# A change to a kernel

A Trainium2 kernel in raw Bass. Each change is traced through the code before it is run; then its result is given, and at the end why.

## The inputs

From the reference program:

~~~python
D_MODEL = 1024
BATCH = 1
SEQ = 256
DEPTH = 2
DEC_BATCH = 8
DEC_SEQ = 16
PAST_LEN = 128
CHUNK = 64
N_META = 16
MIX_WIDTH = D_MODEL
ATTN_WIDTH = MIX_WIDTH // 2
POOL_WIDTH = MIX_WIDTH - ATTN_WIDTH
HEAD_DIM = 64
N_HEADS = ATTN_WIDTH // (2 * HEAD_DIM)
POOL_WINDOWS = (2, 4, 8, 16)
N_POOL_GROUPS = len(POOL_WINDOWS)
POOL_GROUP_WIDTH = POOL_WIDTH // N_POOL_GROUPS
POOL_STATE = max(POOL_WINDOWS) - 1
IN_COLS = 3 * ATTN_WIDTH + POOL_WIDTH
N_EXPERTS = 16
N_EXPERT_GROUPS = 4
EXPERTS_PER_GROUP = N_EXPERTS // N_EXPERT_GROUPS
TOP_K = 2
D_EXPERT = D_MODEL // 2
Q_BLOCK = 128
ALPHA = (2 * DEPTH) ** 0.25
BETA = (8 * DEPTH) ** -0.25
LN_EPS = 1e-5
kernel_name = 'hybrid_stream_diffattn_pool_grouped_moe'
_drawn_inputs = setup_inputs
def setup_inputs(seed: int = 0) -> dict:
    key = jax.random.key(seed)
    ks = jax.random.split(key, 24)
    f32 = jnp.float32
    def nrm(k, shape, scale):
        return jax.random.normal(k, shape, f32) * scale
    v_col_scale = jnp.ones((IN_COLS,), f32).at[2 * ATTN_WIDTH:3 * ATTN_WIDTH].set(BETA)
    return {
        'x_prompt': nrm(ks[0], (BATCH, SEQ, D_MODEL), 1.0),
        'x_sample': nrm(ks[1], (DEC_BATCH, DEC_SEQ, D_MODEL), 1.0),
        'cache_k': nrm(ks[2], (DEPTH, DEC_BATCH, PAST_LEN, N_HEADS, 2 * HEAD_DIM), 1.0),
        'cache_v': nrm(ks[3], (DEPTH, DEC_BATCH, PAST_LEN, N_HEADS, 2 * HEAD_DIM), BETA),
        'state_pool': nrm(ks[4], (DEPTH, DEC_BATCH, POOL_STATE, POOL_WIDTH), 1.0),
        'meta_tokens': nrm(ks[5], (N_META, D_MODEL), 1.0),
        'ln_in_g': 1.0 + nrm(ks[6], (D_MODEL,), 0.05),
        'ln_in_b': nrm(ks[7], (D_MODEL,), 0.02),
        'w_in': nrm(ks[8], (DEPTH, D_MODEL, IN_COLS), D_MODEL ** -0.5) * v_col_scale,
        'lambda_qk': nrm(ks[9], (DEPTH, 4, HEAD_DIM), 0.1),
        'subln_w': 1.0 + nrm(ks[10], (DEPTH, 2 * HEAD_DIM), 0.05),
        'w_pool': nrm(ks[11], (DEPTH, N_POOL_GROUPS, POOL_GROUP_WIDTH, POOL_GROUP_WIDTH), POOL_GROUP_WIDTH ** -0.5),
        'pool_scale': 1.0 + nrm(ks[12], (DEPTH, POOL_WIDTH), 0.1),
        'w_out': nrm(ks[13], (DEPTH, MIX_WIDTH, D_MODEL), MIX_WIDTH ** -0.5 * BETA),
        'ln1_g': 1.0 + nrm(ks[14], (DEPTH, D_MODEL), 0.05),
        'ln1_b': nrm(ks[15], (DEPTH, D_MODEL), 0.02),
        'router_w': nrm(ks[16], (D_MODEL, N_EXPERTS), D_MODEL ** -0.5),
        'router_b': nrm(ks[17], (N_EXPERTS,), 0.01),
        'w_gate': nrm(ks[18], (DEPTH, N_EXPERTS, D_MODEL, D_EXPERT), D_MODEL ** -0.5),
        'w_up': nrm(ks[19], (DEPTH, N_EXPERTS, D_MODEL, D_EXPERT), D_MODEL ** -0.5),
        'w_down': nrm(ks[20], (DEPTH, N_EXPERTS, D_EXPERT, D_MODEL), D_EXPERT ** -0.5 * BETA),
        'ln2_g': 1.0 + nrm(ks[21], (DEPTH, D_MODEL), 0.05),
        'ln2_b': nrm(ks[22], (DEPTH, D_MODEL), 0.02),
    }
def setup_inputs(seed=0):
    import zlib
    import numpy as np
    out = dict(_drawn_inputs(seed))
    spreads = {}
    factors = {}
    for name, (base, spread) in spreads.items():
        noise = np.random.default_rng([zlib.crc32(name.encode()), seed]).standard_normal(out[name].shape)
        drawn = base * np.exp(spread * noise) if base else spread * noise
        out[name] = __import__('jax').numpy.asarray(drawn.astype(out[name].dtype))
    for name, factor in factors.items():
        out[name] = (out[name] * factor).astype(out[name].dtype)
    return out
~~~

## The kernel

This version passes the check below. Parts that the changes do not touch are left out, as marked.

~~~python
from contextlib import ExitStack
import numpy as np
import concourse.bass as bass
from concourse import mybir
F32 = mybir.dt.float32
F32R = mybir.dt.float32r
I32 = mybir.dt.int32
U32 = mybir.dt.uint32
ALU = mybir.AluOpType
ACT = mybir.ActivationFunctionType
X = mybir.AxisListType.X
DEPTH, D, NMETA, SEQ, DB, DS, PAST = 2, 1024, 16, 256, 8, 16, 128
P = 128
KT = D // P
# ... lines 15 to 20 stand in the diff
NE, NG, EPG = 16, 4, 4
DE = 512
ALPHA = float((2 * DEPTH) ** 0.25)
EPS = 1e-5
STATE = 15
WINDOWS = (2, 4, 8, 16)
SLOTS = 6
CH = 4096
GROUP = (3, 2, 1, 0)
# ... lines 30 to 36 left out
NORMS = 4
C_ID, C_LN, C_HALF, C_EARLY = 0, 128, 128 + 16 * NORMS, 130 + 16 * NORMS
C_TRI = C_EARLY
# ... lines 40 to 42 left out
C_SUB, C_SCALE, C_RW, C_RB, C_END = (C_POOL + n for n in (64, 66, 74, 202, 218))
def columns(v):
    return v.reshape(-1, P).T
def table(inputs):
# ... lines 47 to 53 left out
    scale = np.asarray(inputs["pool_scale"]).reshape(DEPTH, NG, P)[:, list(GROUP)]
# ... lines 55 to 86 left out
def tiles_of(l):
    return range(4) if l + 1 < DEPTH else range(3)
# ... lines 89 to 101 left out
CHUNK_ORDER = [m for j in range(-1, 11) for m in CHUNKS_AT[j]]
# ... lines 103 to 126 left out
def program(nc, t, o):
    ctx = ExitStack()
    with ctx:
        start = {}
        def sb(name, shape, dt=F32):
            out = ctx.enter_context(nc.sbuf_tensor(name, shape, dt))
            start[name] = nc.sbuf_base - 4 * int(np.prod(shape[1:]))
            return out
        def rounded(name, base, first, n):
            return nc.alloc_sbuf_tensor_at(name, [P, n], F32R, offset=start[base] + 4 * first)
        def sem(name):
            return ctx.enter_context(nc.semaphore(name))
# ... lines 139 to 145 stand in the diff
        N = sb("N", [P, 4885])
        DD = sb("DD", [P, 4 * NTOK])
        qz = sb("qz", [P, HEADS, DB // 2, 2, 2 * DS])
        wpool = sb("wpool", [P, 4, P])
        cols = sb("cols", [P, DEPTH])
        lam = sb("lam", [P, 8])
        stats = sb("stats", [P, 4, 16])
        gates = sb("gates", [P, 4, 2])
        idx = sb("idx", [P, 2, NE], U32)
        more_rounds = sb("more_rounds", [1, 1], I32)
        ident, tri, ones = (CT[:, c:c + P] for c in (C_ID, C_TRI, C_ONE))
        qT, kT = (QK[:, HEADS * NTOK * i:HEADS * NTOK * (i + 1)].rearrange("p (h n) -> p h n", h=HEADS)
# ... lines 158 to 165 left out
        V = M[:, 4416:6464].rearrange("p (t n) -> p t n", t=4)
# ... lines 167 to 195 left out
        counts = N[:, 0:16]
        seat0 = N[:, 788:1300].rearrange("p (t s) -> p t s", t=4)
        where8 = sb("where8", [P, 8], U32)
        rwg, rwb = sb("rwg", [P, KT, NE]), sb("rwb", [P, KT, NE])
        rw_sum, rw_all = sb("rw_sum", [P, 2, NE]), sb("rw_all", [P, 2, NE])
        offset, lgt, mean_rstd = sb("offset", [P, NE]), sb("lgt", [P, NE]), sb("mean_rstd", [P, 4])
        rw = CT[:, C_RW:C_RW + KT * NE].rearrange("p (k e) -> p k e", k=KT)
        rb_ = CT[:, C_RB:C_RB + NE]
        xg = [M[:, 1024 * i:1024 * i + 1024] for i in range(2)]
        x_hi = [rounded(f"x_hi{i}", "M", 2048 + 1024 * i, 1024) for i in range(2)]
        x_lo = [rounded("x_lo0", "N", 3840, 1024), rounded("x_lo1", "DD", 0, 1024)]
        w_hi = [rounded(f"w_hi{i}", buf, at, SUB) for i, (buf, at) in
# ... lines 208 to 219 stand in the diff
        h_hi_end, h_lo_end = rounded("h_hi_end", "M", 2048, 512), rounded("h_lo_end", "M", 2560, 512)
        ob = [M[:, 4096 + 1024 * i:5120 + 1024 * i] for i in range(2)]
        hid = M[:, 6144:6656]
        gb = M[:, 4160:6208].rearrange("p (k n) -> p k n", k=2)
        gb_two = M[:, 0:2048].rearrange("p (k n) -> p k n", k=2)
        END = DEPTH - 1
        seat_gate = N[:, 400:416]
        at_two = N[:, 416:432].rearrange("p (t k e) -> p t k e", t=4, k=2)
        at_end = N[:, 432:440].rearrange("p (t e) -> p t e", t=4)
        spread = rounded("spread", "N", 440, 2 * NTOK)[:, :].rearrange("p (e n) -> p e n", e=2)
        seat_end = [N[:, 1300 + 512 * e:1812 + 512 * e].rearrange("p (t s) -> p t s", t=4) for e in range(2)]
        ob_hi = [rounded(f"ob_hi{i}", "M", 4096 + 1024 * i, 1024) for i in range(2)]
# ... lines 232 to 234 left out
        TURN_BANKS = [(4, 7), (2, 3), (5, 6), (1, 1)]
# ... lines 236 to 246 left out
        early_in, consts_in, lq_in, gb_in = sem("early_in"), sem("consts_in"), sem("lq_in"), sem("gb_in")
# ... lines 248 to 251 left out
        ln_var, ln_rstd, z_done, h_done = sem("ln_var"), sem("ln_rstd"), sem("z_done"), sem("h_done")
# ... lines 253 to 256 left out
        ft_lo = [sem(f"ft_lo{l}") for l in range(DEPTH)]
        proj_ps, proj_sb, qz_done = sem("proj_ps"), sem("proj_sb"), sem("qz_done")
# ... lines 259 to 280 left out
        h_scaled, mean_done = sem("h_scaled"), sem("mean_done")
        zeros_set, ys_zero = sem("zeros_set"), sem("ys_zero")
        share_ps, share_in = sem("share_ps"), sem("share_in")
        end_hi, h_turned, first_kept = sem("end_hi"), sem("h_turned"), sem("first_kept")
        half_end, end_lo = sem("half_end"), sem("end_lo")
        y_in = [sem(f"y_in{i}") for i in range(4)]
        comb = sem("combined")
        y_out = sem("y_out")
        rank_moved = sem("rank_moved")
        last_mean = sem("last_mean")
        seat0_done, shared = sem("seat0_done"), sem("shared")
        xt_half_ps, xt_half_hi, xt_half_lo = sem("xt_half_ps"), sem("xt_half_hi"), sem("xt_half_lo")
# ... lines 293 to 298 stand in the diff
        OUT_SLOT = (0, 2)
        DENSE = [2, 1, 2, 1, 0, 0]
        def dense_use(s, l, rb):
            return DENSE[s] * l + PAIRS * rb
        def round_use(s, l, rb, r):
            return DENSE[s] * (l + 1) + PAIRS * (rb + r)
        def w_chunk(m):
            h, c = m // 4, m % 4
            lo = w_lo[:, h * CH:(h + 1) * CH]
            return (a.rearrange("p (k n) -> p k n", k=KT)[:, :, c * P:(c + 1) * P] for a in (ring[:, h, :], lo))
        def first_column(l, m):
            return NMETA if m % 4 == Q_ and l + 1 == DEPTH else 0
        def wp(n):
            return wp_hi[n % 4][:, :].rearrange("p (k e) -> p k e", k=KT)
# ... lines 313 to 328 left out
        def xo(what):
            k, c = XO[what]
            hi = XOq[:, k, c] if what == "heads01" else XOhi[:, k, c]
# ... lines 332 to 335 left out
        def xo_rows(k, j):
            c = slice(TC[j], TC[j] + TN[j])
            lo = OTlo[:, k, c] if k < HEADS else D4lo[:, k - HEADS, c]
# ... lines 339 to 343 left out
        def order(q):
            return (0, 1, 3, 2) if q == 0 else tuple(tiles_of((q - 1) // 2))
        def ln_count(q, n):
            return sum(len(order(p)) for p in range(q)) + n + 1
# ... lines 348 to 352 left out
        LN2 = [2, 4]
        TURNED = [0, 4, 8, 8]
        DVE_TURNS = 4
        def sum_count(l, n):
            return sum(len(order(LN2[m])) for m in range(l)) + n + 1
# ... lines 358 to 363 left out
        def turn_rows(n, half, rows):
            at = turn_at(n, 4 * half)
# ... lines 366 to 372 left out
        def _(sp):
            def load(s, view):
                n = view.shape[-1]
                sp.dma_start(ring[:, s, :].rearrange("p (k n) -> p k n", n=n), view).then_inc(landed[s], 16)
# ... lines 377 to 427 left out
            sp.dma_start(H[:, 0, :], t["x_prompt"][0, 0:P, :]).then_inc(x_in[0], 16)
            sp.dma_start(H[:, 1, :], t["x_prompt"][0, P:2 * P, :]).then_inc(x_in[1], 16)
            sp.dma_start(H[0:NMETA, 3, :], t["meta_tokens"]).then_inc(x_in[3], 16)
            sp.dma_start(H[:, 2, :], t["x_sample"].rearrange("b t n -> (b t) n")).then_inc(x_in[2], 16)
            for l in range(DEPTH):
# ... lines 433 to 435 left out
                for s in (1, 3, 2) if l > 0 else range(4):
                    load_in(l, s, more if l > 0 else 0, rb)
                    if l == 0 and s == 0:
                        for k, row in ((0, t["ln_in_g"]), (1, t["ln_in_b"])):
                            sp.dma_start(gb[:, k, :], row.partition_broadcast(P)).then_inc(gb_in, 16)
# ... lines 441 to 443 left out
                        sp.dma_start(CT[:, C_EARLY:C_END], t["table"][:, C_EARLY:C_END]).then_inc(consts_in, 16)
                for half, s in enumerate(OUT_SLOT):
                    sp.wait_ge(proj_ps, 16 * l + 1 + max(POS[4 * s + c] for c in range(4)))
                    load(s, t["w_out"][l, :, 512 * half:512 * half + 512].rearrange("(k p) n -> p k n", p=P))
                    if l == 0:
                        if half == 0:
                            sp.wait_ge(zeros_set, 1)
                        sp.dma_start(ys[half][0:768, :].rearrange("(a p) n -> p a n", p=64),
                                     zeros.unsqueeze(1).broadcast_to([64, 12, D])).then_inc(ys_zero, 16)
                        sp.dma_start(ys[half][768:2 * NTOK, :], zeros[0:32]).then_inc(ys_zero, 16)
# ... lines 454 to 466 left out
                for k, row in ((0, t["ln2_g"][l]), (1, t["ln2_b"][l])):
                    sp.dma_start(gb_two[:, k, :], row.partition_broadcast(P)).then_inc(gb_in, 16)
            for j in tiles_of(DEPTH - 1):
                dst = o["y_prompt"][0, P * j:P * (j + 1), :] if j < 2 else o["y_sample"].rearrange("b t n -> (b t) n")
                sp.wait_ge(h_done, ln_count(LN2[-1], j))
                sp.dma_start(dst, H[:, j, :]).then_inc(y_out, 16)
            sp.wait_ge(y_out, 48)
        @block.tensor
        def _(pe):
            def chunk(s, use):
                pe.wait_ge(landed[s], 16 * (use + 1))
            def turn_z(n):
# ... lines 479 to 483 left out
                for ks in (range(DVE_TURNS), range(DVE_TURNS, KT)):
                    for k in ks:
                        bank, at = turned_at(0, n, k)
# ... lines 487 to 489 left out
            def turn_sum(l, n):
# ... lines 491 to 494 left out
                pe.wait_ge(hx_act, TURNED[q] + n)
                for ks in (range(DVE_TURNS), range(DVE_TURNS, KT)):
                    for k in ks:
                        bank, at = turned_at(q, n, k)
                        mm = pe.transpose(PS[:, bank, at:at + TN[j]], H[0:TN[j], j, k * P:(k + 1) * P],
                                          ident[0:TN[j], 0:TN[j]])
# ... lines 501 to 513 stand in the diff
                pe.wait_ge(hx_dve, TURNED[q] + n + 1)
                pe.wait_ge(hx_act, TURNED[q] + n + 1)
                if n >= 1:
                    pe.wait_ge(ex_done, 4 * l + n)
                for k in range(KT):
                    mm = pe.matmul(PS[0:TN[j], 4, 0:NE], FT[:, k, TC[j]:TC[j] + TN[j]], rwg[:, k, :], start=(k == 0),
                                   stop=(k == KT - 1))
# ... lines 521 to 561 left out
            def term(n, a, b, c, start=False, stop=False):
                for k in range(KT):
                    mm = pe.matmul(PS[:, n % 2, c], a[:, k, :], b[:, k, c], start=(start and k == 0),
                                   stop=(stop and k == KT - 1))
                return mm
            def first_two(l):
                if l > 0:
# ... lines 569 to 574 stand in the diff
                early, late, whole = slice(0, TC[2]), slice(TC[2], NTOK), slice(0, NTOK)
                hi = [wp(n) for n in range(2)]
                lo = [list(w_chunk(CHUNK_ORDER[n]))[1] for n in range(2)]
                pe.wait_ge(ft_hi, 4 * l + 3)
                pe.wait_ge(wp_hi_done, 16 * l + 1)
                term(0, hi[0], FThi, early, start=True)
                pe.wait_ge(wp_lo_done, 16 * l + 1)
                term(0, lo[0], FThi, early)
                pe.wait_ge(ft_lo[l], 3)
                term(0, hi[0], FTlo, early, stop=True)
                pe.wait_ge(wp_hi_done, 16 * l + 2)
                pe.wait_ge(ft_hi, 4 * l + 4)
                term(1, hi[1], FThi, whole, start=True)
                pe.wait_ge(wp_lo_done, 16 * l + 2)
                term(1, lo[1], FThi, whole)
                term(0, hi[0], FThi, late, start=True)
                term(0, lo[0], FThi, late)
                pe.wait_ge(ft_lo[l], 4)
                term(0, hi[0], FTlo, late, stop=True).then_inc(proj_ps, 1)
                term(1, hi[1], FTlo, whole, stop=True).then_inc(proj_ps, 1)
            def proj(l, m):
# ... lines 596 to 607 stand in the diff
                pe.wait_ge(state_in, 16 * (l + 1))
                for g in range(4):
                    mm = pe.transpose(PS[:, bank, g * 120:(g + 1) * 120], spin[0:120, g * P:(g + 1) * P],
                                      ident[0:120, 0:120])
                mm.then_inc(task_ps, 1)
            def rows_turned(l, kind, h):
                bank = task_bank(l, TASK[l][kind, h])
                c, src = {"v": (V_, vT), "u": (U_, D4[:, h, :])}[kind]
                pe.wait_ge(proj_sb, 16 * l + POS[chunk_of(c, h)] + 1)
                for y, x in enumerate((1, 2) if kind == "u" else range(4)):
                    mm = pe.transpose(PS[0:TN[x], bank, y * P:(y + 1) * P], src[:, TC[x]:TC[x] + TN[x]], ident)
                mm.then_inc(task_ps, 1)
            def pooled(l, g):
# ... lines 621 to 628 left out
                pe.matmul(PS[:, bank, 0:NTOK], wpool[:, g, :], D4[:, g, :], start=True, stop=True).then_inc(task_ps, 1)
            def scores(l, i):
# ... lines 631 to 633 left out
                if kind == "frames0":
                    pe.wait_ge(proj_sb, 16 * l + POS[chunk_of(K_, h)] + 1)
# ... lines 636 to 718 left out
            def out_part(l, n, ks, halves=(0, 1), first=False, last=False):
                j = order(LN1[l])[n]
                for k in ks:
                    hi, lo = xo_rows(k, j)
# ... lines 723 to 730 left out
            def out_early(l, j):
                if j == 11:
                    pe.wait_ge(proj_sb, 16 * (l + 1))
# ... lines 734 to 801 left out
            def first_x(l, n):
                tiles = order(LN1[l])
                j = tiles[n]
                pe.wait_ge(h_done, ln_count(LN1[l], n))
# ... lines 806 to 845 left out
            def moe_round(l, rb, r, seated):
# ... lines 847 to 856 left out
                def up_half(i, par, n, js, by_halves=False):
                    E = 16 * (rb + r) + 2 * i + par
                    for j in js:
                        lo = quarter(3 * par + n, j)[1]
# ... lines 861 to 895 left out
                def down(i, par, first, js=range(4), hidden=(h_hi, h_lo), bank=5):
# ... lines 897 to 905 left out
                    for j in js:
                        lo = quarter(5 if par == 0 else 2, j)[1]
# ... lines 908 to 920 left out
                def down_end(E, bank):
                    for half in range(2):
                        e = slice(half * 512, (half + 1) * 512)
                        for j in (2, 3):
                            lo = quarter(2, j)[1]
# ... lines 926 to 1015 left out
            for l in range(DEPTH):
# ... lines 1017 to 1023 left out
                with pe.If(more > 0):
                    pe.wait_ge(sum_kept[l], len(tiles_of(l)))
# ... lines 1026 to 1036 left out
        def _(dve):
# ... lines 1038 to 1046 left out
            def ln_front(q, j):
# ... lines 1048 to 1053 left out
                dve.tensor_scalar(st[:, 14:15], st[:, 13:14], EPS, None, ALU.add).then_inc(ln_var, 1)
            def ln_z(n):
# ... lines 1056 to 1058 left out
                dve.wait_ge(ln_rstd, n + 1)
# ... lines 1060 to 1063 left out
            def ln_h_gain(q, n, out):
                j = order(q)[n]
                if n == 0:
                    dve.wait_ge(gb_in, 32 * (q + 1))
                return did(dve.scalar_tensor_tensor(out, H[0:TN[j], j, :], stats[0:TN[j], j, 12:13],
                                                    gb[0:TN[j], 0, :], ALU.subtract, ALU.mult))
            def ln_h_shift(q, n, src, gained_at):
                j = order(q)[n]
                after(gained_at)
                dve.scalar_tensor_tensor(H[0:TN[j], j, :], src, stats[0:TN[j], j, 15:16], gb[0:TN[j], 1, :], ALU.mult,
                                         ALU.add).then_inc(h_done, 1)
            def turned_h(n):
# ... lines 1076 to 1079 left out
                for k in range(DVE_TURNS):
                    c = C_LN + k
                    bank, at = turned_at(0, n, k)
# ... lines 1083 to 1110 left out
            def ft_rest(q, n):
# ... lines 1112 to 1114 left out
                dve.tensor_tensor(FTlo[:, :, c], FT[:, :, c], FThi[:, :, c].bitcast(F32), ALU.subtract
                                  ).then_inc(ft_lo[0], 1)
            def w_split(l, n):
                w, lo = w_chunk(CHUNK_ORDER[n])
                dve.wait_ge(wp_hi_done, 16 * l + n + 1)
                dve.tensor_tensor(lo, w, wp(n).bitcast(F32), ALU.subtract).then_inc(wp_lo_done, 1)
            def wo_split(l, half, quarter):
                w, hi, lo = wo(half, quarter)
                dve.wait_ge(wo_hi_done, wo_count(l, half, quarter))
                dve.tensor_tensor(lo, w, hi.bitcast(F32), ALU.subtract).then_inc(wo_lo_done, 1)
            def front(l, i):
# ... lines 1126 to 1131 left out
                if kind == "meta":
# ... lines 1133 to 1137 left out
                    dve.tensor_tensor(xm, xm, mx.unsqueeze(2).broadcast_to([NMETA, 8, NMETA]),
                                      ALU.subtract).then_inc(score_max, 1)
# ... lines 1140 to 1207 left out
            def qz_filled(l, h):
                dve.wait_ge(proj_sb, 16 * l + POS[chunk_of(Q_, h)] + 1)
# ... lines 1210 to 1213 left out
            def choose(l, n, offset_at, placed_at):
# ... lines 1215 to 1245 left out
                dve.tensor_tensor(mask[p, j, :], oh[p, j, 0, :], oh[p, j, 1, :], ALU.add).then_inc(mask_done, 1)
# ... lines 1247 to 1274 left out
            def index(rb, r, bank):
                dve.wait_ge(idx_ps, rb + r + 1)
                dve.tensor_scalar(idx[:, :, :], PS[:, bank, 0:2 * NE].rearrange("p (k e) -> p k e", k=2), FAR, None,
                                  ALU.add).then_inc(idx_ready, 1)
                return dve.tensor_copy(seat_gate, PS[:, bank, 2 * NE:3 * NE])
            def last_share(l, partial):
                dve.wait_ge(share_ps, l + 1)
                after(partial)
                dve.tensor_tensor(seat_gate, seat_gate, PS[:, 5, 0:NE], ALU.add).then_inc(share_in, 1)
# ... lines 1284 to 1304 left out
            def moe_round(l, rb, r, seated):
# ... lines 1306 to 1319 left out
                def split_up(i, par, n, js):
                    E = 16 * (rb + r) + 2 * i + par
                    for j in js:
                        w, lo = quarter(3 * par + n, j)
                        dve.wait_ge(up_hi, 8 * E + 4 * n + j + 1)
                        dve.tensor_tensor(lo, w, w_hi[j][:, :].bitcast(F32), ALU.subtract).then_inc(up_lo, 1)
                def split_down(i, par, js):
                    E = 16 * (rb + r) + 2 * i + par
                    for j in js:
                        w, lo = quarter(5 if par == 0 else 2, j)
# ... lines 1330 to 1348 left out
                def first_rest():
                    dve.wait_ge(end_hi, 3 * l + 1)
                    dve.scalar_tensor_tensor(ob_lo[0][:, :].rearrange("p (b n) -> p b n", b=2), PS[:, 5:7, :],
                                             seat_gate[:, NE - 2:NE - 1],
                                             ob_hi[0][:, :].bitcast(F32).rearrange("p (b n) -> p b n", b=2),
                                             ALU.mult, ALU.subtract).then_inc(o_sb, 1)
                def last_rest(half):
                    c = slice(512 * half, 512 * half + 512)
                    dve.wait_ge(end_hi, 3 * l + 2 + half)
                    dve.scalar_tensor_tensor(ob_lo[1][:, c], PS[:, half, :], seat_gate[:, NE - 1:NE],
                                             ob_hi[1][:, c].bitcast(F32), ALU.mult, ALU.subtract).then_inc(end_lo, 1)
# ... lines 1360 to 1447 left out
            def sum_added(l, n, accum_out):
                j = order(LN2[l])[n]
                bank = SUM_BANKS[n]
                dve.wait_ge(sum_ps, sum_count(l, n))
                dve.wait_ge(y_in[j], 32 * (l + 1))
                h = H[0:TN[j], j, :].rearrange("p (b n) -> p b n", b=2)
                return dve.scalar_tensor_tensor(h, PS[0:TN[j], bank:bank + 2, :], 1.0, h, ALU.mult,
                                                ALU.add, accum_out=accum_out)
            def mean_taken(l, n):
                j = order(LN2[l])[n]
                st = stats[0:TN[j], j, :]
                c = did(sum_added(l, n, st[:, 12:13]))
# ... lines 1460 to 1465 stand in the diff
                if n == 0:
                    dve.wait_ge(gb_in, 32 * (LN2[l] + 1))
                dve.wait_ge(mean_done, sum_count(l, n))
                return did(dve.scalar_tensor_tensor(gained_rows[n % 2][p], H[p, j, :], stats[p, j, 13:14],
                                                    gb_two[p, 0, :], ALU.add, ALU.mult))
            def shifted(l, n, c):
                j = order(LN2[l])[n]
                p = slice(0, TN[j])
                after(c)
                dve.wait_ge(ln_rstd, ln_count(LN2[l], n))
                dve.scalar_tensor_tensor(H[p, j, :], gained_rows[n % 2][p], stats[p, j, 15:16], gb_two[p, 1, :],
                                         ALU.mult, ALU.add).then_inc(h_done, 1)
            def turned_rest(l, n):
# ... lines 1479 to 1485 left out
                last.then_inc(ft_lo[l + 1], 1)
            def other_rounds(l, rb, R):
# ... lines 1488 to 1492 left out
                dve.wait_ge(sum_kept[l], len(tiles_of(l)))
# ... lines 1494 to 1496 left out
                dve.wait_ge(rest_in[l], 32 * len(tiles_of(l)))
                dve.memset(PS[:, :, :], 0.0).then_inc(sum_kept[l], 1)
                dve.wait_ge(sum_kept[l], len(tiles_of(l)) + 1)
            def closing(l):
                if l + 1 == DEPTH:
                    for n in range(len(tiles_of(l))):
                        mean_taken(l, n)
                    gain_at = gained(l, 0)
                    for n in range(len(tiles_of(l))):
                        shifted(l, n, gain_at)
                        if n + 1 < len(tiles_of(l)):
# ... lines 1508 to 1530 stand in the diff
            for n, j in enumerate(order(0)):
                dve.wait_ge(x_in[j], 16)
                ln_front(0, j)
                if n >= 1:
                    ln_z(n - 1)
                if n >= 2:
# ... lines 1537 to 1539 left out
            w_split(0, 0)
# ... lines 1541 to 1566 left out
            for l in range(DEPTH):
# ... lines 1568 to 1591 left out
                for n, j in enumerate(tiles):
# ... lines 1593 to 1616 left out
                    dve.wait_ge(ln_rstd, ln_count(q, n))
# ... lines 1618 to 1633 left out
                rb = rb + R
        @block.scalar
        def _(act):
            def load_gb(q, g, b):
                for k, row in ((0, g), (1, b)):
                    act.dma_start(gb[:, k, :], row.partition_broadcast(P)).then_inc(gb_in, 16)
            def load_ck(l, h):
# ... lines 1641 to 1651 stand in the diff
                act.wait_ge(hx_ps, 2 * (TURNED[q] + n) + 2)
                bank, _ = turned_at(q, n, DVE_TURNS)
                act.activation(FT[:, DVE_TURNS:KT, TC[j]:TC[j] + TN[j]],
                               PS[:, bank, :].rearrange("p (k n) -> p k n", k=KT - DVE_TURNS)[:, :, 0:TN[j]], ACT.Copy
                               ).then_inc(hx_act, 1)
            def turned_h(n):
                j = order(0)[n]
                act.wait_ge(hx_ps, 2 * n + 2)
                for k in range(DVE_TURNS, KT):
                    c = C_LN + k
                    bank, at = turned_at(0, n, k)
# ... lines 1663 to 1665 left out
            def ft_split(q, n):
# ... lines 1667 to 1670 left out
                act.activation(FThi[:, :, c], FT[:, :, c], ACT.Copy).then_inc(ft_hi, 1)
            def w_split(l, rb, n):
                m = CHUNK_ORDER[n]
                h = m // 4
                if all(POS[4 * h + c] >= n for c in range(4)):
                    act.wait_ge(landed[h], 16 * (dense_use(h, l, rb) + 1))
                if n >= 4:
                    act.wait_ge(proj_ps, 16 * l + n - 3)
                act.activation(wp(n), list(w_chunk(m))[0], ACT.Copy).then_inc(wp_hi_done, 1)
            def squared_rows(l, n):
                j = order(LN2[l])[n]
                p = slice(0, TN[j])
                act.wait_ge(mean_done, sum_count(l, n))
                if n >= 1:
                    act.wait_ge(ln_var, ln_count(LN2[l], n - 1))
                act.activation(square_rows[p], H[p, j, :], ACT.Square, bias=stats[p, j, 13:14], accum_out=stats[p, j, 14:15]).then_inc(ln_var, 1)
            def squared_last(l, j):
                p = slice(0, TN[j])
# ... lines 1689 to 1694 stand in the diff
                act.wait_ge(h_turned, 4 * l + n + 1)
                for half, bank in enumerate(TURN_BANKS[n]):
                    k = slice(4 * half, 4 * half + 4)
                    last = act.activation(FThi[:, k, c], turn_rows(n, half, TN[j]),
                                          ACT.Copy)
                last.then_inc(ft_hi, 1)
            def proj(l, m):
                h, c, n = m // 4, m % 4, POS[m]
                act.wait_ge(proj_ps, 16 * l + n + 1)
                if c == V_ and h > 0:
# ... lines 1705 to 1711 stand in the diff
                return 4 + i % 2, emptied(l, i)[1]
            def state_kept(l):
                bank, _ = task(l, "state", 0)
                act.activation(stT, PS[:, bank, 0:480].rearrange("p (g n) -> p g n", g=4),
                               ACT.Copy).then_inc(task_act, 1)
            def k_rows(l, heads):
                for h in heads:
# ... lines 1719 to 1721 left out
                    act.activation(kout[:, 0:3, c], PS[:, bank, 0:384].rearrange("p (t e) -> p t e", t=3), ACT.Copy)
                    act.activation(kmeta[:, c], PS[0:NMETA, bank, 384:512], ACT.Copy).then_inc(k_kept, 1)
# ... lines 1724 to 1731 left out
            def v_rows(l, h):
                bank, done = task(l, "v", h)
                dst = V[:, :, h * P:(h + 1) * P]
                act.activation(dst[:, 0:3, :], PS[:, bank, 0:384].rearrange("p (t e) -> p t e", t=3), ACT.Copy)
                act.activation(dst[0:NMETA, 3, :], PS[0:NMETA, bank, 384:512], ACT.Copy).then_inc(task_act, 1)
# ... lines 1737 to 1744 left out
            def u_rows(l, g):
# ... lines 1746 to 1748 left out
                else:
                    act.wait_ge(h_done, ln_count(LN2[l - 1], 3) if l else ln_count(0, 3))
                act.activation(uout, PS[:, bank, 0:256].rearrange("p (t e) -> p t e", t=2),
                               ACT.Copy).then_inc(task_act, 1)
# ... lines 1753 to 1757 left out
            def pooled(l, g):
                bank, _ = task(l, "pm", g)
                if g == 1:
                    act.activation(rw_all[:, :, :].rearrange("p k e -> p (k e)"), PS[:, bank, NTOK:NTOK + 2 * NE],
                                   ACT.Copy).then_inc(rw_in, 1)
                act.activation(D4[:, g, :], PS[:, bank, 0:NTOK], ACT.Copy,
                               scale=CT[:, C_SCALE + 4 * l + g:C_SCALE + 4 * l + g + 1]).then_inc(task_act, 1)
            def exps(l, i):
# ... lines 1766 to 1768 left out
                if kind == "meta":
                    xm = x[0:NMETA].rearrange("p m n -> p (m n)")[:, 0:128]
                    act.activation(xm, xm, ACT.Exp, scale=SCALE).then_inc(exp_done, 1)
# ... lines 1772 to 1778 left out
            def squared(l, i):
                if UNITS[l][i][0] == "meta":
                    bank, _ = task(l, "meta_av", i)
                    for g in range(HEADS):
                        last = act.activation(N[0:NMETA, P * g:P * g + P], PS[0:NMETA, bank, g * P:(g + 1) * P], ACT.Square,
                                              scale=P ** -0.5, accum_out=ssq[0:NMETA, 12 + g:13 + g])
# ... lines 1785 to 1801 left out
            def wo_split(l, rb, half, quarter):
                s = OUT_SLOT[half]
                w, hi, _ = wo(half, quarter)
# ... lines 1805 to 1810 left out
                act.activation(hi, w, ACT.Copy).then_inc(wo_hi_done, 1)
            def xo_split(l, what, task):
                x, hi, _ = xo(what)
                act.wait_ge(task_act, emptied(l, TASK[l][task])[1])
                act.activation(hi, x, ACT.Copy).then_inc(xo_hi, 1)
            def moe_round(l, rb, r, seated):
# ... lines 1817 to 1830 left out
                def split_up(i, par, n, js):
                    E = E0 + 2 * i + par
                    for j in js:
# ... lines 1834 to 1841 left out
                        act.activation(w_hi[j][:, :], quarter(3 * par + n, j)[0], ACT.Copy).then_inc(up_hi, 1)
                def split_down(i, par, js, last=False):
                    E = E0 + 2 * i + par
                    for j in js:
# ... lines 1846 to 1852 left out
                        act.activation(w_hi[j][:, :], quarter(5 if par == 0 else 2, j)[0], ACT.Copy).then_inc(down_hi, 1)
# ... lines 1854 to 1857 left out
                def hid_turned(i, par, hi=h_hi):
                    E = E0 + 2 * i + par
                    act.wait_ge(ht_ps, E + 1)
                    act.activation(hi[:, :], PS[:, 4, :], ACT.Copy).then_inc(ht_hi, 1)
                def result(i, par, bank=5):
# ... lines 1863 to 1868 left out
                    act.activation(ob[par].rearrange("p (b n) -> p b n", b=2), PS[:, bank:bank + 2, :], ACT.Copy,
                                   scale=seat_gate[:, bass.ds(2 * i + par, 1)]).then_inc(o_sb, 1)
                def first_rounded():
                    act.wait_ge(down_used, 4 * (E0 + NE - 2) + 4)
                    act.activation(ob_hi[0][:, :].rearrange("p (b n) -> p b n", b=2), PS[:, 5:7, :], ACT.Copy,
                                   scale=seat_gate[:, NE - 2:NE - 1]).then_inc(end_hi, 1)
# ... lines 1875 to 1925 left out
                if seated:
                    n = NTOK if l == 0 else P * len(tiles_of(l))
                    act.wait_ge(spread_ps, l + 1)
                    act.activation(spread[:, :, 0:n], PS[:, 2:4, 0:n], ACT.Copy).then_inc(spread_sb, 1)
# ... lines 1930 to 1939 left out
                    act.wait_ge(o_sb, E0 + NE - 1)
                    result(PAIRS - 1, 1, 0)
            def closing(l, rb):
                if l + 1 == DEPTH:
                    for n in range(len(tiles_of(l))):
                        squared_rows(l, n)
# ... lines 1946 to 1959 stand in the diff
            act.wait_ge(early_in, 16)
            rb = 0
            act.activation(lam[:, 7:8], CT[:, C_ID:C_ID + 1], ACT.Exp)
            turned_h(0)
            turned_h(1)
            w_split(0, rb, 0)
            ft_split(0, 0)
            ft_split(0, 1)
            turned_h(2)
            ft_split(0, 2)
            w_split(0, rb, 1)
            turned_h(3)
            ft_split(0, 3)
            w_split(0, rb, 2)
# ... lines 1974 to 1980 stand in the diff
                        w_split(l, rb, POS[m] + 3)
                    proj(l, m)
                    if l == 0 and POS[m] == 0:
# ... lines 1984 to 1989 stand in the diff
                    if j % 3 == 0 and 1 < h <= HEADS:
                        load_cv(l, h - 1)
                    if j < 11:
                        for m in CHUNKS_AT[j]:
                            if POS[m] + 3 < 16:
                                w_split(l, rb, POS[m] + 3)
# ... lines 1996 to 2064 left out
        def _(pool):
# ... lines 2066 to 2071 left out
            def ln_power(q, n):
                p = slice(0, TN[order(q)[n]])
                j = order(q)[n]
                pool.wait_ge(ln_var, ln_count(q, n))
                if q in LN1 and n + 1 == len(order(q)):
                    then(pool.tensor_scalar(stats[p, j, 14:15], stats[p, j, 14:15], 1.0 / D, EPS, ALU.mult, ALU.add))
                pool.tensor_tensor(stats[p, j, 15:16], stats[p, j, 14:15], half[p, 0:1], ALU.pow
                                   ).then_inc(ln_rstd, 1)
# ... lines 2080 to 2084 left out
            def row_power(l, n):
                j = order(LN2[l])[n]
                st = stats[0:TN[j], j, :]
                pool.wait_ge(ln_var, ln_count(LN2[l], n))
                then(pool.tensor_scalar(st[:, 14:15], st[:, 14:15], 1.0 / D, EPS, ALU.mult, ALU.add))
                pool.tensor_tensor(st[:, 15:16], st[:, 14:15], half[0:TN[j], 0:1], ALU.pow).then_inc(ln_rstd, 1)
            def results_added(l):
                pool.wait_ge(h_scaled, l + 1)
                for k in range(2):
                    for j in order(LN2[l]):
                        if k == 1:
                            pool.wait_ge(y_in[j], 32 * l + 16)
                        pool.dma_start(H[0:TN[j], j, :], result_rows(l, k, j), accum_op=ALU.add).then_inc(y_in[j], 16)
            def rest_added(l):
                for k in range(2):
                    for j in tiles_of(l):
                        pool.dma_start(H[0:TN[j], j, :], result_rows(l, k, j), accum_op=ALU.add).then_inc(rest_in[l], 16)
                    pool.wait_ge(rest_in[l], 16 * (k + 1) * len(tiles_of(l)))
            def pooling_sums(l, g):
                pool.wait_ge(proj_sb, 16 * l + POS[chunk_of(U_, g)] + 1)
# ... lines 2105 to 2114 left out
                src, s, lo = ue, 1, 0
                for n in range(GROUP[g] + 1):
                    dst = (wa, wb)[n % 2]
# ... lines 2118 to 2120 left out
            def pooling_means(l, g):
# ... lines 2122 to 2129 left out
                pool.tensor_tensor(D4[:, g, DEC:NTOK].rearrange("p (b n) -> p b n", b=DB),
                                   win[:, EXT:EW].rearrange("p (b n) -> p b n", b=DB)[:, :, STATE:STATE + DS],
                                   dec[:, :, STATE:STATE + DS], ALU.subtract).then_inc(d4_done, 1)
            def xo_rest(l, what):
                x, hi, lo = xo(what)
                pool.wait_ge(xo_hi, xo_count(l, what))
                pool.tensor_tensor(lo, x, hi.bitcast(F32), ALU.subtract).then_inc(xo_lo, 1)
# ... lines 2137 to 2163 left out
            def rows_out(l, n):
                j = order(LN1[l])[n]
                pool.wait_ge(h_done, ln_count(LN1[l], n))
                pool.dma_start(xs[P * j:P * j + TN[j], :], H[0:TN[j], j, :]).then_inc(xs_out, 16)
# ... lines 2168 to 2208 left out
            for l in range(DEPTH):
# ... lines 2210 to 2251 left out
                pool.wait_ge(xs_out, 64 * l + 16 * len(tiles_of(l)))
# ... lines 2253 to 2261 left out
                with pool.Else():
                    for j in tiles_of(l):
                        pool.wait_ge(y_in[j], 32 * (l + 1))
                    pool.dma_start(ys[l][0:768, :].rearrange("(a p) n -> p a n", p=64),
                                   zeros.unsqueeze(1).broadcast_to([64, 12, D])).then_inc(ys_again[l], 16)
                    pool.dma_start(ys[l][768:2 * NTOK, :], zeros[0:32]).then_inc(ys_again[l], 16)
# ... lines 2268 to 2316 left out
~~~

## The check

Each version is built for the chip and then run in the instruction-level simulator with its race detector on. The run must end, and the outputs must be finite and agree with the reference within bounds. A version can fail by a data race, a semaphore race, a deadlock, NaN or inf, wrong values, a read of memory that it has not written, or a refusal by the build. The simulator fills memory that was never written with NaN and refuses most reads of bytes that still belong to an earlier tile.

## Change 1, to the kernel above

~~~diff
--- before.py
+++ after.py
@@ -15,6 +15,7 @@
 HEADS, HD = 4, 64
 AW = HEADS * 2 * HD
 NTOK = NMETA + SEQ + DB * DS
+WIDE = NTOK + 2
 TC = [16, 144, 272, 0]
 TN = [128, 128, 128, 16]
 DEC = TC[2]
@@ -139,7 +140,7 @@
         PS = ctx.enter_context(nc.psum_tensor("PS", [P, 8, 512], F32))
         ring = sb("ring", [P, SLOTS, CH])
         H = sb("H", [P, 4, D])
-        FT = sb("FT", [P, KT, NTOK])
+        FT = sb("FT", [P, KT, WIDE])
         QK = sb("QK", [P, 2 * HEADS * NTOK])
         CT = sb("CT", [P, C_END - 0])
         M = sb("M", [P, 7216])
@@ -208,12 +209,13 @@
                 enumerate((("QK", 0), ("N", 2816), ("QK", SUB), ("QK", 2 * SUB)))]
         w_lo = rounded("w_lo", "ring", 0, SLOTS * CH)
         wp_hi = [rounded(f"wp_hi{i}", "ring", 4 * CH + SUB * i, SUB) for i in range(4)]
-        FThi = rounded("FThi", "ring", 5 * CH, KT * NTOK)[:, :].rearrange("p (k n) -> p k n", k=KT)
-        FTlo = rounded("FTlo", "FT", 0, KT * NTOK)[:, :].rearrange("p (k n) -> p k n", k=KT)
+        FThi = rounded("FThi", "ring", 5 * CH, KT * WIDE)[:, :].rearrange("p (k n) -> p k n", k=KT)
+        FTlo = rounded("FTlo", "FT", 0, KT * WIDE)[:, :].rearrange("p (k n) -> p k n", k=KT)
+        diag = [N[:, 1024 + 128 * i:1152 + 128 * i] for i in range(4)]
         wo_hi = [rounded(f"wo_hi{i}", "ring", s * CH, CH)[:, :].rearrange("p (k n) -> p k n", k=KT)
                  for i, s in enumerate((1, 4))]
         XOq = rounded("XOq", "QK", 0, 2 * NTOK)[:, :].rearrange("p (k n) -> p k n", k=2)
-        XOhi = rounded("XOhi", "FT", 0, KT * NTOK)[:, :].rearrange("p (k n) -> p k n", k=KT)
+        XOhi = rounded("XOhi", "FT", 0, KT * WIDE)[:, :].rearrange("p (k n) -> p k n", k=KT)
         OTlo = rounded("OTlo", "M", 2048, HEADS * NTOK)[:, :].rearrange("p (k n) -> p k n", k=HEADS)
         D4lo = rounded("D4lo", "DD", 0, 4 * NTOK)[:, :].rearrange("p (k n) -> p k n", k=4)
         h_hi, h_lo = rounded("h_hi", "M", 6656, 512), rounded("h_lo", "DD", 1024, 512)
@@ -293,6 +295,9 @@
         pool_past_wait = sem("pool_past_wait")
         seat_end_done, spread_ps, spread_sb, sum_ps = (
             sem("seat_end_done"), sem("spread_ps"), sem("spread_sb"), sem("sum_ps"))
+        h_gained, diag_done, bias_hi, shift_in = (
+            sem("h_gained"), sem("diag_done"), sem("bias_hi"), sem("shift_in"))
+        shift_cols = sb("shift_cols", [P, 16])
         sum_kept, rest_in, ys_again = ([sem(f"{what}{l}") for l in range(DEPTH)]
                                        for what in ("sum_kept", "rest_in", "ys_again"))
         block = ctx.enter_context(nc.Block())
@@ -501,13 +506,14 @@
                     mm.then_inc(hx_ps, 1)
             def turn_h(l, n):
                 j = order(LN2[l])[n]
-                pe.wait_ge(h_done, ln_count(LN2[l], n))
+                pe.wait_ge(h_gained, n + 1)
+                pe.wait_ge(diag_done, n + 1)
                 if n == 2:
                     pe.wait_ge(comb, 3 * (l + 1))
                 for k in range(KT):
                     at = turn_at(n, k)
-                    mm = pe.transpose(PS[:, TURN_BANKS[n][k // 4], at:at + TN[j]],
-                                      H[0:TN[j], j, k * P:(k + 1) * P], ident[0:TN[j], 0:TN[j]])
+                    mm = pe.matmul(PS[:, TURN_BANKS[n][k // 4], at:at + TN[j]], H[0:TN[j], j, k * P:(k + 1) * P],
+                                   diag[n][0:TN[j], 0:TN[j]], start=True, stop=True)
                 mm.then_inc(h_turned, 1)
             def logits(l, n):
                 j, q = order(LN1[l])[n], LN1[l]
@@ -569,6 +575,7 @@
                     turn_h(l - 1, 2)
                     turn_h(l - 1, 3)
                     pe.wait_ge(ft_hi, 4 * l + 4)
+                    pe.wait_ge(bias_hi, 1)
                     proj(l, CHUNK_ORDER[0])
                     proj(l, CHUNK_ORDER[1])
                     return
@@ -596,12 +603,12 @@
                 n = POS[m]
                 if n >= 2:
                     pe.wait_ge(proj_sb, 16 * l + n - 1)
-                hi, lo, c = wp(n), list(w_chunk(m))[1], slice(first_column(l, m), NTOK)
+                hi, lo, c = wp(n), list(w_chunk(m))[1], slice(first_column(l, m), WIDE if l > 0 else NTOK)
                 pe.wait_ge(wp_hi_done, 16 * l + n + 1)
                 term(n, hi, FThi, c, start=True)
                 pe.wait_ge(wp_lo_done, 16 * l + n + 1)
                 term(n, lo, FThi, c)
-                pe.wait_ge(ft_lo[l], 4)
+                pe.wait_ge(ft_lo[l], 5 if l > 0 else 4)
                 term(n, hi, FTlo, c, stop=True).then_inc(proj_ps, 1)
             def state_turned(l):
                 bank = task_bank(l, TASK[l]["state", 0])
@@ -1460,6 +1467,26 @@
                 after(c)
                 dve.sem_inc(first_kept if n == 0 else comb, 1)
                 dve.tensor_scalar(st[:, 13:14], st[:, 12:13], -1.0 / D, None, ALU.mult).then_inc(mean_done, 1)
+            def gained_here(l, n):
+                j = order(LN2[l])[n]
+                p = slice(0, TN[j])
+                if n == 0:
+                    dve.wait_ge(gb_in, 32 * (LN2[l] + 1))
+                dve.wait_ge(mean_done, sum_count(l, n))
+                dve.wait_ge(ln_var, ln_count(LN2[l], n))
+                dve.scalar_tensor_tensor(H[p, j, :], H[p, j, :], stats[p, j, 13:14], gb_two[p, 0, :], ALU.add,
+                                         ALU.mult).then_inc(h_gained, 1)
+            def bias_rest(l):
+                b = C_LN + 16 * LN2[l] + KT
+                dve.wait_ge(bias_hi, 1)
+                dve.tensor_tensor(FTlo[:, :, NTOK:WIDE], CT[:, b:b + KT].unsqueeze(2).broadcast_to([P, KT, 2]),
+                                  FThi[:, :, NTOK:WIDE].bitcast(F32), ALU.subtract).then_inc(ft_lo[l + 1], 1)
+            def rows_finished(l):
+                dve.wait_ge(h_turned, 4)
+                dve.wait_ge(ln_rstd, ln_count(LN2[l], 3))
+                for n, j in enumerate(tiles_of(l + 1)):
+                    dve.scalar_tensor_tensor(H[:, j, :], H[:, j, :], stats[:, j, 15:16], gb_two[:, 1, :], ALU.mult,
+                                             ALU.add).then_inc(h_done, 2 if n == 2 else 1)
             def gained(l, n):
                 j = order(LN2[l])[n]
                 p = slice(0, TN[j])
@@ -1508,23 +1535,21 @@
                             gain_at = gained(l, n + 1)
                     return
                 mean_taken(l, 0)
-                gain0 = gained(l, 0)
-                shifted(l, 0, gain0)
                 mean_taken(l, 1)
-                gain1 = gained(l, 1)
+                gained_here(l, 0)
                 mean_taken(l, 2)
-                shifted(l, 1, gain1)
-                gain2 = gained(l, 2)
+                gained_here(l, 1)
                 mean_taken(l, 3)
-                shifted(l, 2, gain2)
-                gain3 = gained(l, 3)
-                shifted(l, 3, gain3)
+                gained_here(l, 2)
+                gained_here(l, 3)
                 w_split(l + 1, 0)
                 for n in range(4):
                     turned_rest(l, n)
+                bias_rest(l)
                 w_split(l + 1, 1)
                 w_split(l + 1, 2)
                 w_split(l + 1, 3)
+                rows_finished(l)
             w_read = {}
             then(dve.memset(lam[:, 6:7], EPS))
             then(dve.memset(qz[:, :, :, :, :].rearrange("p h c o t -> p (h c o t)"), 0.0))
@@ -1641,11 +1666,13 @@
                 if h > 0:
                     act.wait_ge(score_ps, BASE[l] + 3 * h)
                 elif l > 0:
-                    act.wait_ge(h_done, ln_count(LN2[l - 1], 3))
+                    act.wait_ge(h_gained, 4)
                 act.dma_start(M[:, 0:1024], t["cache_k"][l, h]).then_inc(ck_in, 16)
             def load_cv(l, h):
                 if h > 0:
                     act.wait_ge(cv_used, HEADS * l + h)
+                elif l > 0:
+                    act.wait_ge(h_done, ln_count(LN2[l - 1], 3))
                 act.dma_start(M[:, 1024:2048], t["cache_v"][l, h]).then_inc(cv_in, 16)
             def turned_sum(q, n):
                 j = order(q)[n]
@@ -1689,6 +1716,16 @@
                 act.wait_ge(last_mean, l + 1)
                 act.activation(square_rows[p], H[p, j, :], ACT.Square, scale=-1.0, bias=stats[p, j, 12:13],
                                accum_out=stats[p, j, 14:15]).then_inc(ln_var, 1)
+            def diagonal(l, n):
+                j = order(LN2[l])[n]
+                p = slice(0, TN[j])
+                act.wait_ge(ln_rstd, ln_count(LN2[l], n))
+                act.activation(diag[n][p, 0:TN[j]], ident[p, 0:TN[j]], ACT.Copy, scale=stats[p, j, 15:16]
+                               ).then_inc(diag_done, 1)
+            def bias_rounded(l):
+                b = C_LN + 16 * LN2[l] + KT
+                act.activation(FThi[:, :, NTOK:WIDE], CT[:, b:b + KT].unsqueeze(2).broadcast_to([P, KT, 2]), ACT.Copy
+                               ).then_inc(bias_hi, 1)
             def turned_hi(l, n):
                 j = order(LN2[l])[n]
                 c = slice(TC[j], TC[j] + TN[j])
@@ -1705,7 +1742,13 @@
                     act.wait_ge(task_ps, TASK_BASE[l] + TASK[l]["v", h - 1] + 1)
                 dst = {Q_: qT[:, h, :], K_: kT[:, h, :], V_: vT, U_: D4[:, h, :]}[c]
                 at = slice(first_column(l, m), NTOK)
-                act.activation(dst[:, at], PS[:, n % 2, at], ACT.Copy).then_inc(proj_sb, 1)
+                if l > 0:
+                    act.activation(shift_cols[:, n:n + 1], PS[:, n % 2, NTOK:NTOK + 1], ACT.Copy).then_inc(shift_in, 1)
+                    act.wait_ge(shift_in, n + 1)
+                    act.activation(dst[:, at], PS[:, n % 2, at], ACT.Identity,
+                                   bias=shift_cols[:, n:n + 1]).then_inc(proj_sb, 1)
+                else:
+                    act.activation(dst[:, at], PS[:, n % 2, at], ACT.Copy).then_inc(proj_sb, 1)
             def task(l, kind, n):
                 i = TASK[l][kind, n]
                 act.wait_ge(task_ps, TASK_BASE[l] + i + 1)
@@ -1946,14 +1989,19 @@
                     return
                 squared_rows(l, 0)
                 squared_rows(l, 1)
+                diagonal(l, 0)
+                squared_rows(l, 2)
+                diagonal(l, 1)
                 turned_hi(l, 0)
-                squared_rows(l, 2)
+                bias_rounded(l)
+                squared_rows(l, 3)
+                diagonal(l, 2)
                 w_split(l + 1, rb, 0)
+                diagonal(l, 3)
                 turned_hi(l, 1)
-                squared_rows(l, 3)
-                w_split(l + 1, rb, 1)
                 turned_hi(l, 2)
                 turned_hi(l, 3)
+                w_split(l + 1, rb, 1)
                 w_split(l + 1, rb, 2)
                 w_split(l + 1, rb, 3)
             act.dma_start(CT[:, 0:C_EARLY], t["table"][:, 0:C_EARLY]).then_inc(early_in, 16)
@@ -1974,7 +2022,8 @@
             for l in range(DEPTH):
                 act.dma_start(spin[0:120, :], t["state_pool"][l].rearrange("b s n -> (b s) n")).then_inc(state_in, 16)
                 load_ck(l, 0)
-                load_cv(l, 0)
+                if l == 0:
+                    load_cv(l, 0)
                 act.dma_start(wpool[:, :, :], t["w_pool"][l].rearrange("g c e -> c g e")).then_inc(wpool_in, 16)
                 for m in CHUNKS_AT[-1]:
                     if l == 0 or POS[m] > 0:
@@ -1984,6 +2033,8 @@
                         act.wait_ge(lam_sum, DEPTH)
                         act.activation(lam[:, 2:6], lam[:, 2:6], ACT.Exp).then_inc(lam_exp, 1)
                 state_kept(l)
+                if l > 0:
+                    load_cv(l, 0)
                 units = len(UNITS[l])
                 for j in range(15):
                     h = j // 3
~~~

### Trace

1. The diff in order.
 - `WIDE = NTOK + 2` is 402. `FT`, `FThi`, `FTlo` and `XOhi` get row length 402.
 - `diag` is four 128-column views over `N[:, 1024:1536]`.
 - New semaphores are `h_gained, diag_done, bias_hi, shift_in`, and `shift_cols` is a new [128,16] buffer.
 - `turn_h` becomes a matmul of `H` by `diag[n]`, waiting `h_gained` and `diag_done`.
 - `first_two` adds a wait on `bias_hi`. `proj` uses columns to 402 and `ft_lo` 5 when l > 0.
 - DVE gets `gained_here`, `bias_rest` and `rows_finished`, and a new order in `closing`.
 - ACT: `load_ck` waits `h_gained` 4, `load_cv` waits `h_done`. `diagonal`, `bias_rounded` and the `shift_cols` evacuation are added, `closing` is reordered, and `load_cv(1, 0)` moves behind `state_kept`.

2. Algebra. Tile n of `H` becomes (h − mean)·gain. The matmul computes `H.T @ diag`, so each token column is scaled by its rstd and the shift is absent. Columns 400 and 401 carry the shift vector through the same weights. ACT copies PSUM column 400 to `shift_cols[:, n]` and adds it with `ACT.Identity, bias=...`. Since W·(x+b) = Wx + Wb, the projection agrees. The shift index is `C_LN + 16*LN2[0] + KT` = 128+32+8 = 168, giving 168:176, inside the 64 norm columns 128:192. The fill is in left-out lines, so the printed code neither confirms nor contradicts that it is the shift.

3. Shapes. `FThi` ends at 20480+8·402 = 23696, under 24576. `FTlo` and `XOhi` take 3216, exactly `FT`. The projection writes columns up to 402 of a 512-column bank, which the Trainium skill on PSUM allows. Layer 1 widths are 402, or 386 for Q. SBUF growth is 64 + 64 bytes. Beside slot 5 itself and `w_lo`, which spans the whole ring, what else may sit in ring columns 23680:23696 is in left-out lines.

4. Does anyone read columns 400:402 before they are written? For l = 0, `c` ends at `NTOK`. For l = 1, `bias_rounded` writes `FThi` and increments `bias_hi`, which PE waits on before `proj`. `bias_rest` writes `FTlo` and gives `ft_lo[1]` its fifth increment after four from `turned_rest`. The wait for 5 covers all five.

5. Does `diag` land on live seating data? `diag[0]` is 1024:1152, `diag[1]` 1152:1280, `diag[2]` 1280:1408, `diag[3]` 1408:1536. `seat_end[0]` tile 0 is 1300:1428, tile 1 is 1428:1556, tile 3 is 1684:1812. `diagonal(0,2)` follows `ln_rstd` of n=2, hence its variance, its mean and `sum_ps` of n=2. Tiles 0 and 1 have then been summed, since matmuls complete in program order, and tile 3's columns are untouched. `spread` (440:1240) overlaps the first two diagonals, `seat0` (788:1300) the first three. `spread` feeds the end seats, which precede the sums. The last readers of `seat0` are not printed. Nor is the address of `square_rows`, which ACT writes after `diagonal(0,0)`. Both remain open, with no printed line showing an overlap in time.

6. `gained_here` in place. It waits `mean_done` (sum and mean complete) and `ln_var` of the same n, so ACT's Square has read the row and its bias. `h_gained` then orders PE's read. `rows_finished` waits `h_turned` 4, so all turns have read `H`, and by PE's own wait on `h_gained` the DVE writes have landed. That also closes the same-engine read after write. Its `stats` read waits `ln_rstd` count 4+4+4 = 12.

7. Run the cycle of waits.
 - DVE: mean0, mean1, gained0 (`ln_var` 1), mean2, gained1 (2), mean3, gained2 (3), gained3 (4).
 - ACT: squared0, squared1, diagonal0, squared2 (mean2), diagonal1, turned_hi0, bias, squared3 (mean3), diagonal2, w_split0, diagonal3, the rest.
 - gained0 needs only squared0. mean2 needs only gained0 ahead of it. squared3 needs mean3, which needs gained1, which needs squared1.
 - turned_hi0 needs PE turn 0, whose two inputs are gained0 and diagonal0, both earlier.
 - gained3 needs squared3, already issued. DVE's `w_split(1,0)` then needs ACT's, issued after diagonal2.
 No cycle appears.

8. Could an earlier turn now overwrite a sum bank still being read? The old h_done for n=0 followed mean0, for n=1 mean2, for n=2 mean3. The new `h_gained` follows mean1, mean2 and mean3. Each is as strong or stronger, and n=2 keeps its `comb` wait. Each bank is written with `start=True` per block, clearing bits and not data, and nothing accumulates there, so blocks stay intact.

9. Bank 1 holds turn 3 and then projection 1. DVE's `turned_rest(0,3)` must be done with it. Projection 0 waits `ft_lo[1]` 5 before its last term, and PE reaches projection 1 only after that wait.

10. `h_done` accounting. `rows_finished` covers tiles 0, 1, 2 with increments 1+1+2 = 4, from 8 to 12. Layer 1's norm then starts at 13 as `ln_count` expects. Meta tile 3 is left unshifted; `tiles_of(1)` is `range(3)`, so the printed row loops of layer 1 omit it, while its keys come through `FT` plus the shift.

11. `gb_two` occupies `M[:, 0:2048]`. The cached-key load writes 0:1024, the gain, and waits `h_gained` 4. The value load writes 1024:2048, the shift, and waits `h_done` 12, which completes every shift read. ACT may block there, but `rows_finished` needs turns and rstd and stands behind `turned_rest`, `bias_rest` and `w_split` 1 to 3, whose ACT halves were issued in `closing`. The hang question closes.

12. Did removal of the old `h_done` order expose another layer-1 writer? The `spin` load follows `turned_hi(0,3)`, so every diagonal has been read. `u_rows` keeps its `h_done` wait in the printed branch. Other early writers use `H` or the shift half only if left-out addresses say so.

13. Operand rules. The diagonal uses Copy with a pointer scale, a form `pooled` already uses. Identity takes an SBUF bias from a PSUM input, and the skill's ScalarE page gives bias as a pointer operand. `shift_in` n+1 orders ACT's own write before the bias read; 16 increments meet waits 1 to 16. `bias_rest` has both inputs starting at partition 0. PE reads `H` and `diag` as fp32 from partition 0.

14. Weighing. Printed counts, shapes and order all close. The riskiest new access is `diag` over `N`, closed for `seat_end` by the `sum_ps` → mean → variance → `ln_rstd` chain. The runner-up is the late shift read of `M[:, 1024:2048]`, closed by `load_cv`'s `h_done` wait. The remaining exposure is an unseen alias such as `square_rows`. The forecast is a pass.

Verdict before the run: it passes the check (chance of passing: 77 in 100).

### Result

The version failed with a data race.

~~~text
RaceCondition: Single-core race (core 0)
WRITE(N) without proper synchronization with prior op READ(spread_74) which is PE instruction #2371, but this WRITE is only synchronized with PE instructions through #2363.
Prior Instruction I-2824 :  PE Matmult out=[dt.float32@PS_set+512:[[4096, 128], [1, 512]]] in=[dt.float32r@x_lo1_52_set+512:[[1024, 128], [1, 512]], dt.float32r@spread_74_set+656:[[800, 128], [1, 128]]] start_tensor_calc=False stop_tensor_calc=True tile_size=(128, 128) tile_position=(0, 0)  update:S[sum_ps]++1
Current Instruction I-10896 : ACT Activation wait:S[ln_rstd]>=9 out=[dt.float32@N_set+1024:[[4885, 128], [1, 128]]] in=[dt.float32@CT_set:[[1616, 128], [1, 128]], 0, dt.float32@stats_set+15:[[64, 128], [1, 1]], 0] func=ActivationFunctionType.Copy  update:S[diag_done]++1
~~~

## Trying a fix

The earlier read is a PE matmul with `update:S[sum_ps]++1` over `spread` columns 656:784, that is e=1, tokens 256:384, the sum of tile 2. `spread` starts at N 440, so it reads N 1096:1224. The current write is `diagonal(0, 0)`: `ln_rstd` 9, N 1024:1152. The message orders it after PE #2363 only, but the read is #2371; `squared_rows(l, 1)` brings only the second mean, hence sum 1. The change's `diag` line set this off: the sums read `spread` directly. `diag[1]`, N 1152:1280, also meets tile 3's likely columns, N 1224:1240. The repair must hold the first diagonal behind all four sums. A wait for `sum_count(l, 3)` at n=0 covers every later diagonal in ACT order, without new space or an unprinted address.

~~~diff
--- before.py
+++ after.py
@@ -1720,4 +1720,6 @@
                 j = order(LN2[l])[n]
                 p = slice(0, TN[j])
+                if n == 0:
+                    act.wait_ge(sum_ps, sum_count(l, 3))
                 act.wait_ge(ln_rstd, ln_count(LN2[l], n))
                 act.activation(diag[n][p, 0:TN[j]], ident[p, 0:TN[j]], ACT.Copy, scale=stats[p, j, 15:16]
~~~

The count is 4, reached when the last matmul of the fourth sum completes, so every `spread` read precedes every diagonal. The first two squares are still issued before the wait, so DVE can go on to the third mean. The new risk is a deadlock if the unprinted PE order puts `turn_h(0, 0)` before the fourth sum; the `sum_kept` wait for all tiles makes that unlikely. A hidden alias, such as `square_rows`, may still show. Chance of passing: 70 in 100.

The patched version passed the check.

The pass confirms that four sums finish before the first diagonal without a deadlock, which the try had guessed about unprinted PE order; it was not run on a chip. The printed `sum_kept` wait of PE stands under `pe.If(more > 0)`, so it speaks only for that branch. The patch orders the write after the reads; the columns still overlap. "must hold the first diagonal behind all four sums" is too strong: three cover `diag[0]`, and `diag[1]` likely needs the fourth. The first diagonal can no longer run beside the fourth sum. "tokens 256:384" are `spread` columns: `TC[2]` is 272.

## Why change 1 failed

A write over bytes of an operand must follow the completion of every earlier matmul that reads those bytes, and a semaphore count covers only the matmuls up to that count. The rule comes from the message. Before the change the turn used `ident` and wrote nothing to this part of `N`. The Trainium skill's overview calls unsynchronised concurrent access to one memory a real hazard, so a chip could multiply by diagonal entries in place of seat weights (not run).

The trace in hindsight. Step 5 went wrong. It saw the overlap of `spread` with the first two diagonals, then closed it with "`spread` feeds the end seats, which precede the sums". No line was quoted for that. Printed lines point the other way: `spread` is an F32R operand of `2 * NTOK` columns, filled from `PS[:, 2:4, 0:n]` by an ACT copy that increments `spread_sb`. A rounded operand of that shape beside `ob_hi` and `sum_ps` suggests that the sums read it.

The step counted sums only for `diagonal(0, 2)` against `seat_end`, not for the first two diagonals. In the failing version `diagonal(0, 1)` follows only `squared_rows(l, 2)`, so the third sum. Against the fourth sum's likely read inside `diag[1]` that is a likely second race, which no run tested alone; the wait in the patched version precedes that write too. Step 14 inherits the error: it calls `diag` over `N` closed, but gives a chain for `seat_end` alone.

To carry over. When scratch is placed over a buffer that several per-tile matmuls read, list the columns of each tile's read. Then count, for each new write, how many of those matmuls its waits cover.
